# A change to a kernel

A Trainium2 kernel in raw Bass. Each change is traced through the code before it is run; then its result is given, and at the end why.

## The inputs

From the reference program:

~~~python
D_MODEL = 1024
BATCH = 1
SEQ = 128
DEPTH = 2
DEC_BATCH = 1
DEC_SEQ = 512
PAST_LEN = 128
GRID_W = 64
HEAD_DIM = 64
H_A = 4
H_B = 8
H_C = 8
KV_C = 2
NA_KH = 8
NA_KW = 16
ROPE_THETA = 10000.0
N_EXPERTS = 16
N_GROUPS = 4
EXPERTS_PER_GROUP = N_EXPERTS // N_GROUPS
TOP_K = 2
D_EXPERT = 256
Q_BLOCK = 128
N_BRANCH = 3
BRANCH_W = H_B * HEAD_DIM
LN_EPS = 1e-5
RMS_EPS = 1e-6
IN_SPLITS = (2 * H_A * HEAD_DIM, 2 * H_A * HEAD_DIM, H_A * 2 * HEAD_DIM,
             H_B * HEAD_DIM, H_B * HEAD_DIM, H_B * HEAD_DIM,
             H_C * HEAD_DIM, KV_C * HEAD_DIM, KV_C * HEAD_DIM)
V_PIECES = (2, 5, 8)
kernel_name = 'hybrid_diffusion_parallel_mixer_step'
~~~

The reference program's inputs, by name, type and shape:

~~~text
x_prompt: float32 [1, 128, 1024]
x_sample: float32 [1, 512, 1024]
c: float32 [1, 1024]
cache_a_k: float32 [1, 2, 128, 2, 4, 64]
cache_a_v: float32 [1, 2, 128, 4, 128]
cache_b_k: float32 [1, 2, 128, 8, 64]
cache_b_v: float32 [1, 2, 128, 8, 64]
cache_c_k: float32 [1, 2, 128, 2, 64]
cache_c_v: float32 [1, 2, 128, 2, 64]
c_ctx: float32 [1024]
w_mod: float32 [2, 1024, 6144]
b_mod: float32 [2, 6144]
w_in: float32 [2, 1024, 3840]
w_gate: float32 [2, 1024, 3072]
b_gate: float32 [2, 3072]
lam: float32 [2, 4, 64]
a_subln: float32 [2, 128]
rpb: float32 [2, 8, 15, 31]
c_qnorm: float32 [2, 64]
c_knorm: float32 [2, 64]
w_br: float32 [2, 3, 512, 1024]
w_o: float32 [2, 1024, 1024]
ln_g: float32 [2, 2, 1024]
ln_b: float32 [2, 2, 1024]
w_router: float32 [1024, 16]
router_bias: float32 [16]
moe_w1: float32 [2, 16, 1024, 256]
moe_w3: float32 [2, 16, 1024, 256]
moe_w2: float32 [2, 16, 256, 1024]
~~~

## The kernel

This version passes the check below. Parts that the changes do not touch are left out, as marked.

~~~python
import math
import numpy as np
import concourse.bass as bass
from concourse import mybir
from contextlib import ExitStack
D = 1024
KB = D // 128
DEPTH = 2
LAT = 4
NT = LAT + 1
CTX = LAT
TOK = NT * 128
LTOK = LAT * 128
HD = 64
NE = 16
DE = 256
GRID_W, ROWS, NA_KW = 64, 8, 16
GW = GRID_W // LAT
# ... lines 19 to 52 left out
MOE0 = WALL.index(("w1", 0))
# ... lines 54 to 59 stand in the diff
    order = []
# ... lines 61 to 77 left out
PRELOADED = 3
# ... lines 79 to 97 left out
def loads_by(layer, i):
    first = PRELOADED if layer else 0
# ... lines 100 to 104 left out
def stores(layer, e, n):
    return layer * len(range(n, NB, 2)) + len(range(n, e, 2))
# ... lines 107 to 124 left out
def build_kernel(nc, A, OUT):
    f32, bf16, u32, i32 = mybir.dt.float32, mybir.dt.bfloat16, mybir.dt.uint32, mybir.dt.int32
    ALU, ACT, AX = mybir.AluOpType, mybir.ActivationFunctionType, mybir.AxisListType
    ctx = ExitStack()
    def sb(name, shape):
        return ctx.enter_context(nc.sbuf_tensor(name, shape, f32))
    sems = []
    def sem(name):
        s = ctx.enter_context(nc.semaphore(name))
        sems.append(s)
        return s
    with ctx:
# ... lines 137 to 139 left out
        ident = sb("ident", [128, 128])
# ... lines 141 to 155 left out
        nlam = sb("nlam", [128, 1])
# ... lines 157 to 163 stand in the diff
        idx = ctx.enter_context(nc.sbuf_tensor("idx", [128, NE + 1], u32))
        yrow = ctx.enter_context(nc.sbuf_tensor("yrow", [128, 2, NT], u32))
        ovi = ctx.enter_context(nc.sbuf_tensor("ovi", [128, EXTRA + 1], i32))
        small_i = sb("small_i", [128, 2])
# ... lines 168 to 173 left out
        small = sb("small", [128, 64])
        R = sb("R", [128, 27136])
        def area(start, size):
            return R[:, start:start + size]
        QT = area(0, 2560).rearrange("p (b t) -> p b t", b=4)
        KT = area(2560, 3072).rearrange("p (s t) -> p s t", s=4)
        V = area(5632, 3072).rearrange("p (t e) -> p t e", t=6)
        P = area(8704, 2560).rearrange("p (s a k) -> p s a k", s=2, a=2)
        oT = area(11264, 2560).rearrange("p (b t) -> p b t", b=4)
        PT = area(13824, 1280).rearrange("p (a k) -> p a k", a=2)
        MB = area(15104, 2560).rearrange("p (s k) -> p s k", s=2)
# ... lines 185 to 198 left out
        lnst = area(26112, 16 * NT).rearrange("p (t a) -> p t a", t=NT)
# ... lines 200 to 208 left out
        ovq = area(12960, 6 * 64).rearrange("p (a c) -> p a c", a=6)
# ... lines 210 to 221 left out
        zf = zT[:].rearrange("p k t -> p (k t)")
        xg = zf[:, 0:3072].rearrange("p (s n) -> p s n", s=3)
        xgT = zf[:, 3072:5120].rearrange("p (s k t) -> p s k t", s=2, k=KB)
        ysb = area(0, 2048).rearrange("p (s n) -> p s n", s=2)
        he = area(2048, 512).rearrange("p (s m t) -> p s m t", s=2, m=2)
        sig = area(2560, 256).rearrange("p (m t) -> p m t", m=2)
        hot = area(10240, 640).bitcast(bf16).rearrange("p (s t n) -> p s t n", s=2, t=NT)
        slot_w = area(2816, NB * NE).rearrange("p (b e) -> p b e", b=NB)
# ... lines 230 to 240 stand in the diff
        score_all = ps[:, 0:4, :].rearrange("p b n -> p (b n)")
        pair_score = score_all[:, 0:1792].rearrange("p (a n) -> p a n", a=2)[:, :, 0:640]
# ... lines 243 to 248 stand in the diff
        ident_in, xt_in = sem("identity_loaded"), [sem(f"x_tile_loaded_{t}") for t in range(NT)]
# ... lines 250 to 253 left out
        count_in = sem("counting_loaded")
# ... lines 255 to 263 left out
        a_n, v_first = sem("normed_x_ready"), sem("x_centred")
# ... lines 265 to 270 left out
        v_chain = sem("dve_chain")
# ... lines 272 to 274 left out
        mrow_out = sem("mod_rows_stored")
# ... lines 276 to 281 stand in the diff
        pe_rank, pe_idx, pe_xg = sem("ranks_counted"), sem("slots_filled"), sem("tokens_transposed")
        v_h2, v_rt, v_hot, v_idx, v_nmr = sem("h2_ready"), sem("chosen_ready"), sem("slot_onehot_ready"), sem("slot_tokens_ready"), sem("mean_ready")
        v_yrow, v_ov = sem("output_rows_ready"), sem("extra_blocks_ready")
# ... lines 285 to 290 left out
        a_gsel, v_y = sem("latent_gate_taken"), sem("expert_output_kept")
# ... lines 292 to 295 left out
        v_lam, v_x = sem("lambda_dots"), sem("x_final")
# ... lines 297 to 303 left out
            def step(self, ins, s, wait=True):
                ins.then_inc(s, 1)
                self.n[s.num] = self.n.get(s.num, 0) + 1
                if wait:
                    self.eng.wait_ge(s, self.n[s.num])
# ... lines 309 to 340 left out
        def chunk_banks(c):
            br, kind, i, n = c
# ... lines 343 to 369 left out
        MB_ZERO = (256, 896)
# ... lines 371 to 384 left out
        def scale_power(pool, ch, t):
            pool.wait_ge(v_lnv, t + 1)
            ch.step(nc.gpsimd.tensor_tensor(lnst[:, t, 15:16], small[:, 32 + t:33 + t], half[:, 0:1], ALU.pow), g_rs)
# ... lines 388 to 396 left out
        def mod_columns(ch, src):
# ... lines 398 to 402 left out
            term = small[:, 40:56].rearrange("p (k v) -> p k v", v=2)
            gain, offset = (lncol[:, a, :].unsqueeze(2).to_broadcast([128, KB, 2]) for a in range(2))
# ... lines 405 to 415 stand in the diff
            for t in range(4):
                fetch_outputs(pool, t)
            scale_power(pool, ch, 0)
            fetch_outputs(pool, 4)
            for t in range(1, NT):
                scale_power(pool, ch, t)
# ... lines 422 to 431 left out
        def keep_gated(ch, e, w, s):
            ch.step(nc.vector.scalar_tensor_tensor(ysb[:, e % 2, :], flat(4, 1024), w, gsel[e % 2], ALU.mult, ALU.mult), s)
# ... lines 434 to 441 left out
        for layer in range(DEPTH):
            pieces, n_pieces = STREAM[layer], len(STREAM[layer])
            last_layer = layer + 1 == DEPTH
            tail_slots = [slot_of(layer, i) for i in range(n_pieces - 3, n_pieces)]
            with nc.Block() as block:
                @block.sync
                def _(sp):
                    if layer == 0:
                        sp.dma_start(cs[:], A["cs"]).then_inc(cs_in, 16)
                        sp.dma_start(sel[:], A["sel"]).then_inc(sel_in, 16)
                    def slot_free(i):
                        j = held_by(layer, i)
                        if j is not None:
                            by_dve, count = taken_by(layer, j)
                            sp.wait_ge(v_freed if by_dve else freed, count)
                    def load(i, lay, at):
                        s = slot_of(layer, i)
                        sp.dma_start(ring[:, s, :], A["wall"][lay, at]).then_inc(full[s], 16)
                    if layer:
                        for t in range(NT):
                            sp.wait_ge(yt_in[t], 32)
                    for i in range(PRELOADED if layer else 0, n_pieces - 3):
                        slot_free(i)
                        lay, what = pieces[i]
                        load(i, lay, WALL.index(what))
                    sp.wait_ge(v_ov, 1)
                    first = sp.value_load(ovi[0:1, 0:1], min_val=0, max_val=3 * (NE - 1))
                    for n, i in enumerate(range(n_pieces - 3, n_pieces)):
                        slot_free(i)
                        load(i, layer, first + (MOE0 + n))
                    if last_layer:
                        sp.dma_start(rowsF[:], A["last_rows"]).then_inc(last_rows_in, 16)
                    if not last_layer:
                        for n in range(PRELOADED):
                            slot_free(n_pieces + n)
                            lay, what = STREAM[layer + 1][n]
                            load(n_pieces + n, lay, WALL.index(what))
                    last = n_pieces + (0 if last_layer else PRELOADED)
                    for i in range(last - SLOTS, last):
                        sp.wait_ge(full[slot_of(layer, i)], 16 * loads_by(layer, i))
                @block.gpsimd
                def _(pool):
                    ch = Chain(pool)
# ... lines 485 to 491 stand in the diff
                        pool.wait_ge(y_init, 16 * len(range(1, EXTRA, 4)))
                        fetch_and_scale(pool, ch, layer - 1)
                    def powers(dst, src):
                        ch.step(nc.gpsimd.tensor_tensor(dst, src, half[:, 0:dst.shape[1]], ALU.pow), g_sq)
                    def load_bias(b):
                        pool.dma_start(WB[:], A["bias"][layer, 2 * b:2 * b + 2].rearrange("s p r u -> p s r u")).then_inc(bias_in, 16)
# ... lines 498 to 507 left out
                    for br in range(3):
# ... lines 509 to 511 left out
                        elif layer:
                            for t in range(NT):
                                pool.wait_ge(a_n, t + 1)
                            pool.dma_start(A["x_state"].rearrange("t p n -> p t n"), x[:]).then_inc(x_out, 16)
                        pool.dma_start(KT[:, 0:ns, 640:768], A["cache_kT"][layer, br][:, 0:ns, :]).then_inc(cache_k_in, 16)
                        pool.dma_start(V[:, 5, 0:vw], A["cache_v"][layer, br][:, 0:vw]).then_inc(cache_v_in, 16)
                        if br == 1:
                            if layer == 0:
                                pool.wait_ge(consts_in, 16 * len(names))
# ... lines 521 to 526 stand in the diff
                        for c in CHUNKS[br]:
# ... lines 528 to 534 left out
                            if typ == "k" and turned(c):
                                pool.wait_ge(a_copy, AU.index(PU.index((br, c, units(c) - 1))) + 1)
                                pool.dma_start(OUT["bk"][layer].rearrange("p (b t) -> p b t", b=4), KT[:, :, LTOK:TOK]).then_inc(new_k_out, 16)
# ... lines 538 to 565 left out
                    pool.dma_start(rows[:], A["rows"][layer]).then_inc(rows_in, 16)
                    pool.wait_ge(mrow_out, 16 * 2 * STRIPS)
                    def spread(dst, q, s):
                        for v in range(2):
                            pool.dma_start(dst[:, v, :], A["mrows"][v, q].partition_broadcast(128)).then_inc(s, 16)
# ... lines 571 to 575 left out
                    if not last_layer:
                        pool.wait_ge(v_z, 3 * KB)
                        pool.dma_start(par[:], A["par"][layer + 1]).then_inc(next_par_in, 16)
# ... lines 579 to 581 left out
                    def gather(e, s):
                        pool.indirect_dma_start(out=xg[:, s, :], out_offset=None, in_=A["h_rows"],
                                                in_offset=bass.IndirectOffsetOnAxis(ap=idx[:, e:e + 1], axis=0)).then_inc(xg_in[s], 16)
                    pool.wait_ge(h_out[0], 16 * ((NT + 1) // 2))
                    pool.wait_ge(h_out[1], 16 * (NT // 2))
                    def gather_weights(e):
                        if e >= 3:
                            pool.wait_ge(v_y, e - 2)
                        pool.indirect_dma_start(out=slot_w[:, e, :], out_offset=None, in_=A["comb"],
                                                in_offset=bass.IndirectOffsetOnAxis(ap=idx[:, e:e + 1], axis=0)).then_inc(wg_in[e % 3], 16)
# ... lines 592 to 602 left out
                    for n in range(3):
                        pool.wait_ge(wg_in[n], 16 * len(range(n, NB, 3)))
# ... lines 605 to 608 left out
                    if layer == 0:
                        pool.wait_ge(count_in, 16)
# ... lines 611 to 615 left out
                    if not last_layer:
                        pool.wait_ge(next_par_in, 16)
# ... lines 618 to 624 stand in the diff
                    by_pe = [i for i in range(n_pieces) if not summed_by_dve(layer, i)]
                    def take(kind, j=0):
                        i = by_pe[piece[0] + j]
                        assert pieces[i][1][0] == kind, (pieces[i], kind)
# ... lines 629 to 661 left out
                    def transpose_x(t, bank):
# ... lines 663 to 666 left out
                        else:
                            pe.wait_ge(a_n, t + 1)
# ... lines 669 to 988 left out
                    for t in range(NT):
                        last = nc.tensor.matmul(ps[:, 4, 256:256 + NE], ones[:], selbf[:, t, :], start=t == 0, stop=t == NT - 1)
                    last.then_inc(pe_rank, 1)
                    def fill_slots(e):
# ... lines 993 to 1000 stand in the diff
                        if e:
# ... lines 1002 to 1013 left out
                    def expert_out(e, w):
                        pe.wait_ge(v_he, e + 1)
                        if e:
                            pe.wait_ge(v_y, e)
# ... lines 1018 to 1025 left out
                    for e in range(NB):
# ... lines 1027 to 1040 left out
                        if e + 3 < NB:
# ... lines 1042 to 1047 stand in the diff
                    ch = Chain(act)
                    def gate_lambda():
                        act.wait_ge(v_lam, 2)
                        ch.step(nc.scalar.activation(small[:, 2:4], small[:, 0:2], ACT.Exp), a_lam)
# ... lines 1052 to 1061 left out
                    def store_mod(g):
                        for j in range(STRIPS):
                            q, half_row = divmod(STRIPS * (g - 1) + j, 2)
                            act.dma_start(A["mrows"][:, q, 512 * half_row:512 * half_row + 512], modraw[32 * j:32 * j + 2, :]).then_inc(mrow_out, 16)
                        n_stored[0] += 1
                    def modulate(t):
                        v = int(t == CTX)
                        for k in range(KB // 2 if layer else KB):
# ... lines 1070 to 1074 left out
                            ch.step(nc.scalar.activation(hT[:, k, 128 * t:128 * t + 128], src, ACT.Identity, scale=modcol[:, KB + k, v:v + 1],
                                                         bias=modcol[:, k, v:v + 1]), a_hT)
                    def norm_tile(t):
                        act.wait_ge(v_nmr, t + 1)
                        ch.step(nc.scalar.activation(x[:, t, :], x[:, t, :], ACT.Identity, scale=lnst[:, t, 15:16], bias=lnst[:, t, 14:15]), a_n)
                    if layer == 0:
                        act.dma_start(ident[:], A["ident"]).then_inc(ident_in, 16)
                        for t in range(NT):
                            act.dma_start(x[:, t, :], A["x"][t]).then_inc(xt_in[t], 16)
                        act.dma_start(par[:], A["par"][0]).then_inc(par_in, 16)
# ... lines 1085 to 1103 left out
                    def keep_unit(q):
                        br, c, t = PU[QU[q]]
                        act.wait_ge(pe_tp, q + 1)
                        nb = 2 if c == 7 else 4
# ... lines 1108 to 1112 left out
                    def project(br):
                        if br == 2:
                            act.wait_ge(new_k_out, 32)
                        for c in CHUNKS[br]:
                            for t in range(units(c)):
# ... lines 1118 to 1121 left out
                                if i in AU:
# ... lines 1123 to 1136 left out
                                    elif turned(c):
                                        b, part = divmod(t, 2)
                                        dst, src = (QT if c == 3 else KT)[:, b, 320 * part:320 * part + 320], ps[:, bank_of(i), 0:320]
# ... lines 1140 to 1179 left out
                    def exps(br, i):
# ... lines 1181 to 1188 left out
                        for a in range(2):
                            dst = P[:, i % 2, a, 0:w]
# ... lines 1191 to 1193 left out
                    def keep_probs(br, i, cs_):
                        for c in cs_:
# ... lines 1196 to 1198 left out
                            if i and br == 0:
                                dst, src = PT[:, 0, :], flat(3, 640)
                            else:
                                w = 512 if i == 0 or br == 2 else width(br, lat(i)[1])
                                dst, src = PT[:, c, 0:w], ps[:, 3 + c, 0:w]
                            ch.step(nc.scalar.copy(dst, src), a_pt)
                    def keep_out(u):
                        act.wait_ge(pe_at, u + 1)
                        src = ps[:, 3, :]
                        dst = oT[:, :, 512:640] if u == 0 else oT[:, u - 1, 0:512]
# ... lines 1209 to 1222 left out
                    for br in range(3):
# ... lines 1224 to 1230 left out
                        if layer == 0 and br == 0:
                            for lo in range(NE + 1, NE + EXTRA, 4):
                                n = min(4, NE + EXTRA - lo)
                                act.dma_start(A["y_rows"][lo:lo + n], A["x"][0:n]).then_inc(y_init, 16)
# ... lines 1235 to 1239 left out
                    def store_h2(t):
                        act.wait_ge(v_h2, t + 1)
                        act.dma_start(A["h_rows"][128 * t:128 * t + 128, :], h2[:, t % 2, :]).then_inc(h_out[t % 2], 16)
# ... lines 1243 to 1245 left out
                    for t in range(NT):
                        act.dma_start(x[:, t, :], (A["x_state"] if layer else A["x"])[t]).then_inc(xt_in[t], 16)
# ... lines 1248 to 1266 left out
                    def store_output(e):
                        act.wait_ge(v_y, e + 1)
                        act.dma_start(A["y_rows"][e], ysb[:, e % 2, :]).then_inc(y_out[e % 2], 16)
                    keep_tokens(0)
                    act.wait_ge(v_w, 1)
                    act.dma_start(A["comb"].rearrange("(t p) e -> p t e", p=128), route[:, 7]).then_inc(w_out, 16)
                    gates_ready = 2 + 10 + 2 + (2 if layer else 0)
# ... lines 1274 to 1287 stand in the diff
                    V_ = nc.vector
# ... lines 1289 to 1323 left out
                    if layer == 0:
# ... lines 1325 to 1337 left out
                        lambdas()
# ... lines 1339 to 1345 stand in the diff
                        lambdas()
                        for t in range(NT + 1):
                            if t:
                                negated_mean(t - 1)
                            if t < NT:
                                dve.wait_ge(yt_in[t], 32)
# ... lines 1352 to 1381 left out
                    def unit(i):
# ... lines 1383 to 1402 left out
                        if c == 6:
                            dst = tok[:, q % 2, :].rearrange("p (h d) -> p h d", d=HD)
                        else:
                            both = tok[:, q % 2, 0:256].rearrange("p (h a d) -> p h a d", h=2, a=2)
                            dst = both[:, :, 0, :]
# ... lines 1408 to 1441 left out
                    def next_partials(s):
                        k, v = divmod(s - 1, 2)
# ... lines 1444 to 1449 stand in the diff
                            ins = V_.tensor_scalar(next_acc[v], w, c, None, ALU.mult)
# ... lines 1451 to 1647 left out
                    def op2(dst, a, b, op):
                        ch.step(V_.tensor_tensor(dst, a, b, op), v_chain)
                    def wide(a, n):
                        return a.to_broadcast([128, NT, n])
                    turned_, selv, m_, val, gap, lost = (plane(k) for k in range(6))
# ... lines 1653 to 1677 left out
                    both, w_, rank1, rk1, er = (plane(k) for k in (6, 7, 8, 9, 11))
# ... lines 1679 to 1683 left out
                    def slot_onehot(e):
                        if e >= 2:
                            dve.wait_ge(pe_idx, e - 1)
                        if e == NE:
                            further_ranks(ch, 0)
                            ch.step(V_.tensor_tensor(hot[:, e % 2], route[:, 13, :, 0:1].to_broadcast([128, NT, 128]),
                                                     iota1[:].unsqueeze(1).to_broadcast([128, NT, 128]), ALU.is_equal), v_hot)
                            return
                        ch.step(V_.tensor_tensor(hot[:, e % 2], rk1[:, :, e:e + 1].to_broadcast([128, NT, 128]),
                                                 iota1[:].unsqueeze(1).to_broadcast([128, NT, 128]), ALU.is_equal), v_hot)
# ... lines 1694 to 1699 stand in the diff
                    slot_tokens(0)
# ... lines 1701 to 1711 left out
                    flag, pos, pos2, code = (ovq[:, k, :] for k in range(2, 6))
                    ch.step(V_.tensor_scalar(n_e, ps[:, 4, 256:256 + NE], 1.0, None, ALU.add), v_chain)
                    ch.step(V_.tensor_scalar(rank1, rank, 1.0, None, ALU.add), v_rank)
                    nb = BLOCKS - 1
# ... lines 1716 to 1729 left out
                    for k in range(2):
                        if k == 0:
                            ch.step(V_.tensor_scalar(c3, ebase[:, 1, :].unsqueeze(2).to_broadcast([128, NE, nb]), 3.0, None, ALU.mult), v_chain)
                        else:
                            op2(c3, thr[:, 0:nb].unsqueeze(1).to_broadcast([128, NE, nb]), thr[:, 0:nb].unsqueeze(1).to_broadcast([128, NE, nb]), ALU.max)
                            ch.step(V_.tensor_scalar(c3, c3, -1.0, None, ALU.add), v_chain)
# ... lines 1736 to 1749 stand in the diff
                    ch.step(V_.reduce_max(T[0][:, :, 1:2], val, axis=AX.X), v_chain)
                    op2(T[0][:, :, 0:1], T[0][:, :, 0:1], T[0][:, :, 1:2], ALU.subtract)
# ... lines 1752 to 1757 left out
                    def keep_output(e):
# ... lines 1759 to 1764 left out
                        if stores(layer, e, e % 2):
                            dve.wait_ge(y_out[e % 2], 16 * stores(layer, e, e % 2))
# ... lines 1767 to 1794 left out
            with nc.If(n_extra > 1):
                with nc.Fori(1, n_extra) as j:
                    with nc.Block() as block:
                        @block.sync
                        def _(sp):
                            first = sp.value_load(ovi[0:1, bass.ds(j, 1)], min_val=0, max_val=3 * (NE - 1))
                            for n, s in enumerate(tail_slots):
                                sp.dma_start(ring[:, s, :], A["wall"][layer, first + (MOE0 + n)]).then_inc(full[s], 16)
                            for s in tail_slots:
                                sp.wait_ge(full[s], 16)
                        @block.gpsimd
                        def _(pool):
                            pool.wait_ge(v_idx, 1)
                            pool.indirect_dma_start(out=xg[:, 0, :], out_offset=None, in_=A["h_rows"],
                                                    in_offset=bass.IndirectOffsetOnAxis(ap=idx[:, NE:NE + 1], axis=0)).then_inc(xg_in[0], 16)
                            pool.indirect_dma_start(out=slot_w[:, NE, :], out_offset=None, in_=A["comb"],
# ... lines 1811 to 1822 stand in the diff
                                last = nc.tensor.transpose(ps[:, 2 + k // 4, 128 * (k % 4):128 * (k % 4) + 128],
                                                           xg[:, 0, 128 * k:128 * k + 128], ident[:])
                            last.then_inc(pe_xg, 1)
                            pe.wait_ge(a_xg, 1)
                            for n, s in enumerate(tail_slots[0:2]):
                                pe.wait_ge(full[s], 16)
                                w = ring[:, s, :].rearrange("p (k n) -> p k n", k=KB)
                                for m in range(2):
                                    for k in range(KB):
                                        last = nc.tensor.matmul(ps[:, 0, 128 * (2 * n + m):128 * (2 * n + m) + 128], w[:, k, 128 * m:128 * m + 128],
                                                                xgT[:, 0, k, :], start=k == 0, stop=k == KB - 1)
                            last.then_inc(pe_h, 1)
                            pe.wait_ge(v_he, 1)
                            pe.wait_ge(full[tail_slots[2]], 16)
                            w = ring[:, tail_slots[2], :].rearrange("p (m n) -> p m n", m=2)
                            for n in range(2):
# ... lines 1839 to 1844 stand in the diff
                            nc.scalar.copy(xgT[:, 0].rearrange("p k t -> p (k t)"), flat(2, 1024)).then_inc(a_xg, 1)
                            act.wait_ge(pe_h, 1)
# ... lines 1847 to 1855 stand in the diff
                            further_ranks(ch, bass.ds(j, 1))
# ... lines 1857 to 1863 stand in the diff
                            dve.wait_ge(a_esg, 1)
                            bank = ps[:, 0, :].rearrange("p (j m t) -> p j m t", j=2, m=2)
                            ch.step(nc.vector.scalar_tensor_tensor(sig, sig, 1.0, bank[:, 0], ALU.add, ALU.mult), v_chain)
                            ch.step(nc.vector.scalar_tensor_tensor(he[:, 0], sig, 0.5, bank[:, 1], ALU.mult, ALU.mult), v_he)
                            dve.wait_ge(wg_in[0], 16)
                            extra_weight(ch)
# ... lines 1870 to 1877 stand in the diff
            def _(sp):
                for t in range(NT):
                    sp.wait_ge(v_x, t + 1)
                    sp.dma_start(OUT["y"][t], x[:, t, :]).then_inc(x_out, 16)
                sp.wait_ge(x_out, 16 * NT)
# ... lines 1883 to 1904 stand in the diff
                    ch.step(nc.vector.tensor_scalar(small[:, 32 + t:33 + t], lnst[:, t, 13:14], 1.0 / D, LN_EPS, ALU.mult, ALU.add), v_lnv)
                def centred(t):
                    ch.step(nc.vector.scalar_tensor_tensor(x[:, t, :], x[:, t, :], lnst[:, t, 14:15], rowsF[:, 0, :], ALU.add, ALU.mult), v_chain)
                def scaled(t):
                    dve.wait_ge(g_rs, t + 1)
                    ch.step(nc.vector.scalar_tensor_tensor(x[:, t, :], x[:, t, :], lnst[:, t, 15:16], rowsF[:, 1, :], ALU.mult, ALU.add), v_x)
                dve.wait_ge(last_rows_in, 16)
                summed(0)
                for t in range(NT):
                    if t == 0:
                        summed(1)
                    variance(t)
                    centred(t)
                    if t + 2 < NT:
                        summed(t + 2)
                    scaled(t)
# ... lines 1921 to 1932 left out
    return (np.ascontiguousarray(a.transpose(1, 0, 2).astype(np.float32)) for a in (c, s))
# ... lines 1934 to 1947 left out
def lay_out(i):
    f = np.float32
    L = DEPTH
# ... lines 1951 to 1966 left out
    a["rbias"] = np.broadcast_to(i["router_bias"], (128, NE))
# ... lines 1968 to 1978 stand in the diff
        return w.reshape(-1, 128, n1 - n0).transpose(1, 0, 2).reshape(128, -1)
    wall = np.empty((L, len(WALL), 128, PIECE), f)
# ... lines 1981 to 2036 left out
    for b in range(4):
        for m in range(2):
            lo = 64 * m
# ... lines 2040 to 2049 left out
    bias = np.empty((L, 8, ROWS, GW, ROWS, 3 * GW), f)
# ... lines 2051 to 2055 left out
def kernel(**inputs):
    import concourse.bacc as bacc
    from concourse.bass_utils import run_bass_kernel_spmd
    arrays = {"in_" + k: v for k, v in lay_out({k: np.asarray(v) for k, v in inputs.items()}).items()}
    f32 = mybir.dt.float32
    nc = bacc.Bacc("TRN2", target_bir_lowering=False, num_devices=1)
# ... lines 2062 to 2068 stand in the diff
              "bv": (DEPTH, 128, 512), "ck": (DEPTH, 128, 128), "cv": (DEPTH, 128, 128)}
    OUT = {k: nc.dram_tensor("out_" + k, s, f32, kind="ExternalOutput").ap() for k, s in shapes.items()}
    build_kernel(nc, A, OUT)
# ... lines 2072 to 2079 left out
~~~

## The check

Each version is built for the chip and then run in the instruction-level simulator with its race detector on. The run must end, and the outputs must be finite and agree with the reference within bounds. A version can fail by a data race, a semaphore race, a deadlock, NaN or inf, wrong values, a read of memory that it has not written, or a refusal by the build. The simulator fills memory that was never written with NaN and refuses most reads of bytes that still belong to an earlier tile.

## Change 1, to the kernel above

~~~diff
--- before.py
+++ after.py
@@ -54,6 +54,9 @@
 BLOCKS = TOK // 128
 EXTRA = (2 * TOK - 1) // 128
 NB = NE + 1
+ZERO_ROW = (NE + EXTRA) * 128
+UNFILLED = 4096.0
+EARLY = 2
 def mods_behind(n):
     return [(g, k) for g in (1, 2) for k in range(sum(MOD_ORDER[g - 1][:n]), sum(MOD_ORDER[g - 1][:n + 1]))]
 def stream(layer):
@@ -157,7 +160,7 @@
         modcol = sb("modcol", [128, 16, 2])
         lt = ctx.enter_context(nc.sbuf_tensor("lt", [128, 128], bf16))
         ones = ctx.enter_context(nc.sbuf_tensor("ones", [128, 128], bf16))
-        tokid = ctx.enter_context(nc.sbuf_tensor("tokid", [128, NT, 2], bf16))
+        tokid = ctx.enter_context(nc.sbuf_tensor("tokid", [128, NT, 3], bf16))
         selbf = ctx.enter_context(nc.sbuf_tensor("selbf", [128, NT, NE], bf16))
         iota1 = sb("iota1", [128, 128])
         ebase = sb("ebase", [128, 2, NE])
@@ -230,11 +233,16 @@
         extra_w = area(2816 + NB * NE, NE + 1)
         in_ctx = area(2816 + NB * NE + 32, 2 * NB).rearrange("p (v b) -> p v b", v=2)
         gsel = [area(4096, 1024), area(17920, 1024)]
+        own_tokens = area(3200, TOK).rearrange("p (t n) -> p t n", t=NT)
+        further_tokens = area(17920, TOK).rearrange("p (t n) -> p t n", t=NT)
+        last_second = [area(8192, 1024), area(9216, 1024), area(13824, 1024), area(14848, 1024), zf[:, 2048:3072]]
         Y2 = area(8704, 5120).rearrange("p (t n) -> p t n", t=NT)
         ps = ctx.enter_context(nc.psum_tensor("ps", [128, 8, 512], f32))
         rowsF = area(24064, 2048).rearrange("p (a n) -> p a n", a=2)
         def raw_logits(t):
             return ps[:, 5, 128:128 + NE] if t == CTX else ps[:, 4, NE * t:NE * t + NE]
+        def end_banks(t):
+            return (4, 5) if t % 2 else (6, 7)
         def flat(bank, n):
             return ps[:, bank:bank + 2, :].rearrange("p b n -> p (b n)")[:, 0:n]
         sg = [zT[:], SG, SG]
@@ -243,6 +251,8 @@
         bank_score = score_all.rearrange("p (a n) -> p a n", a=2)[:, :, 0:512]
         y_init = ctx.enter_context(nc.semaphore("output_rows_filled"))
         y_out = [ctx.enter_context(nc.semaphore(f"expert_outputs_stored_{n}")) for n in range(2)]
+        y1_last = [ctx.enter_context(nc.semaphore(f"first_outputs_added_{t}")) for t in range(NT)]
+        y2_last = [ctx.enter_context(nc.semaphore(f"second_outputs_gathered_{t}")) for t in range(NT)]
         last_rows_in = ctx.enter_context(nc.semaphore("last_rows_loaded"))
         full = [sem(f"piece_loaded_{s}") for s in range(SLOTS)]
         freed, v_freed = sem("pieces_used_by_pe"), sem("pieces_used_by_dve")
@@ -276,6 +286,8 @@
         g1_in, g_in, g2_in = sem("first_gate_loaded"), sem("modulation_rows_loaded"), sem("second_gate_loaded")
         h_out = [sem("expert_inputs_stored_0"), sem("expert_inputs_stored_1")]
         extra_out = sem("extra_outputs_stored")
+        zero_out, v_own = sem("zero_row_stored"), sem("block_tokens_ready")
+        pe_end, pe_more, v_more = sem("outputs_summed_by_pe"), sem("further_outputs_summed"), sem("further_outputs_added")
         xg_in = [sem(f"tokens_gathered_{s}") for s in range(3)]
         yt_in = [sem(f"outputs_gathered_{t}") for t in range(NT)]
         a_xg, a_ln = sem("expert_input_kept"), sem("x_scaled")
@@ -405,11 +417,22 @@
             ch.step(nc.vector.tensor_tensor(term, scale, offset, ALU.mult), v_chain)
             ch.step(nc.vector.tensor_tensor(shift, shift, term, ALU.add), v_chain)
             ch.step(nc.vector.tensor_tensor(scale, scale, gain, ALU.mult), v_mod)
-        y_all = A["y_rows"].rearrange("b p n -> (b p) n")
+        y_all = A["y_all"]
         def fetch_outputs(pool, t):
             first, second = (bass.IndirectOffsetOnAxis(ap=yrow[:, k, t:t + 1], axis=0) for k in range(2))
             pool.indirect_dma_start(out=x[:, t, :], out_offset=None, in_=y_all, in_offset=first, compute_op=ALU.add).then_inc(yt_in[t], 16)
             pool.indirect_dma_start(out=Y2[:, t, :], out_offset=None, in_=y_all, in_offset=second).then_inc(yt_in[t], 16)
+        def fetch_last(pool, t):
+            first, second = (bass.IndirectOffsetOnAxis(ap=yrow[:, k, t:t + 1], axis=0) for k in range(2))
+            pool.indirect_dma_start(out=last_second[t], out_offset=None, in_=y_all, in_offset=second).then_inc(y2_last[t], 16)
+            pool.indirect_dma_start(out=x[:, t, :], out_offset=None, in_=y_all, in_offset=first, compute_op=ALU.add).then_inc(y1_last[t], 16)
+        def block_tokens(ch, dst, counted):
+            ch.step(nc.vector.tensor_scalar(small_i[:, 1:2], counted[:, 2:3], UNFILLED, 1.0 - UNFILLED, ALU.mult, ALU.add), v_chain)
+            ch.step(nc.vector.tensor_tensor(small_i[:, 1:2], small_i[:, 1:2], small_i[:, 0:1], ALU.add), v_chain)
+            ch.step(nc.vector.tensor_scalar(small[:, 56:56 + NT], iota1[:, 0:NT], -128.0, 128.0, ALU.mult, ALU.add), v_chain)
+            ch.step(nc.vector.tensor_tensor(small[:, 56:56 + NT], small[:, 56:56 + NT], small_i[:, 1:2].to_broadcast([128, NT]), ALU.add), v_chain)
+            ch.step(nc.vector.tensor_tensor(dst, small[:, 56:56 + NT].unsqueeze(2).to_broadcast([128, NT, 128]),
+                                            iota1[:].unsqueeze(1).to_broadcast([128, NT, 128]), ALU.is_equal), v_own)
         def fetch_and_scale(pool, ch, layer):
             for n in range(2):
                 pool.wait_ge(y_out[n], 16 * stores(layer, NB, n))
@@ -485,7 +508,7 @@
                     if layer == 0:
                         ch.step(nc.gpsimd.memset(half[:], -0.5), g_half)
                         pool.wait_ge(pe_mod, 1)
-                        pool.dma_start(zf[:, 0:256 + 2 * NT], A["counting"]).then_inc(count_in, 16)
+                        pool.dma_start(zf[:, 0:256 + 3 * NT], A["counting"]).then_inc(count_in, 16)
                         for n, t in names:
                             pool.dma_start(t[:], A[n]).then_inc(consts_in, 16)
                     else:
@@ -521,6 +544,9 @@
                             load_bias(0)
                             for lo in MB_ZERO:
                                 ch.step(nc.gpsimd.memset(MB[:, :, lo:lo + 128], 0.0), g_zero)
+                            if layer == 0:
+                                zero_row = y_all[ZERO_ROW:ZERO_ROW + 1, :].rearrange("r (p n) -> (r p) n", p=8)
+                                pool.dma_start(zero_row, MB[0:8, 0, MB_ZERO[0]:MB_ZERO[0] + 128]).then_inc(zero_out, 16)
                             for g in range(LAT):
                                 masked_bias(0, g)
                             load_bias(1)
@@ -618,7 +644,16 @@
                     pool.wait_ge(g2_in, 32)
                     for s in range(3):
                         pool.wait_ge(xg_in[s], 16 * len(range(s, NB, 3)))
+                    if layer == 0:
+                        pool.wait_ge(zero_out, 16)
                     pool.dma_reset(all_sems)
+                    if last_layer:
+                        for n in range(2):
+                            pool.wait_ge(y_out[n], 16 * stores(layer, NE, n))
+                        pool.wait_ge(v_x, NT)
+                        pool.wait_ge(v_yrow, 2)
+                        for t in range(EARLY):
+                            fetch_last(pool, t)
                 @block.tensor
                 def _(pe):
                     piece, owed, waited = [0], [0], set()
@@ -993,8 +1028,9 @@
                         pe.wait_ge(v_hot, e + 1)
                         if e:
                             pe.wait_ge(v_idx, e)
+                        w = 3 if e == NE else 2
                         for t in range(NT):
-                            last = nc.tensor.matmul(ps[:, 6, 0:2], hot[:, e % 2, t, :], tokid[:, t, :], start=t == 0, stop=t == NT - 1)
+                            last = nc.tensor.matmul(ps[:, 6, 0:w], hot[:, e % 2, t, :], tokid[:, t, 0:w], start=t == 0, stop=t == NT - 1)
                         last.then_inc(pe_idx, 1)
                     def transpose_tokens(e):
                         pe.wait_ge(xg_in[e % 3], 16 * (e // 3 + 1))
@@ -1042,6 +1078,12 @@
                             fill_slots(e + 3)
                     expert_out(NB - 1, take("w2"))
                     used(1)
+                    if last_layer:
+                        pe.wait_ge(v_own, 1)
+                        pe.wait_ge(v_y, NB)
+                        for n in range(2):
+                            nc.tensor.matmul(ps[:, end_banks(0)[n], :], own_tokens[:, 0, :], ysb[:, NE % 2, 512 * n:512 * n + 512],
+                                             start=True, stop=False, skip_group_check=True)
                     assert piece[0] == len(by_pe)
                 @block.scalar
                 def _(act):
@@ -1274,14 +1316,15 @@
                     for e in range(NB):
                         if e + 1 < NB:
                             keep_tokens(e + 1)
+                        if e:
+                            store_output(e - 1)
                         act.wait_ge(pe_h, e + 1)
                         if e:
                             act.wait_ge(v_he, e)
                         ch.step(nc.scalar.activation(sig.rearrange("p m t -> p (m t)"), ps[:, e % 2, 0:256], ACT.Tanh, scale=0.5), a_esg)
-                        if e:
-                            store_output(e - 1)
                         slot_gate(act, ch, e, gates_ready)
-                    store_output(NB - 1)
+                    if not last_layer:
+                        store_output(NB - 1)
                 @block.vector
                 def _(dve):
                     ch = Chain(dve)
@@ -1339,7 +1382,7 @@
                         dve.wait_ge(count_in, 16)
                         ch.step(V_.tensor_copy(lt[:], zf[:, 0:128]), v_chain)
                         ch.step(V_.tensor_copy(ones[:], zf[:, 128:256]), v_chain)
-                        ch.step(V_.tensor_copy(tokid[:].rearrange("p t k -> p (t k)"), zf[:, 256:256 + 2 * NT]), v_chain)
+                        ch.step(V_.tensor_copy(tokid[:].rearrange("p t k -> p (t k)"), zf[:, 256:256 + 3 * NT]), v_chain)
                         dve.wait_ge(consts_in, 16 * len(names))
                         ch.step(V_.tensor_scalar(rbias[:], rbias[:], 0.5, None, ALU.add), v_chain)
                     else:
@@ -1444,6 +1487,7 @@
                         i = pieces.index((layer + 1, ("mod", 0, k)))
                         if s == 1:
                             dve.wait_ge(new_k_out, 16 * 3)
+                            dve.wait_ge(zero_out, 16)
                         dve.wait_ge(full[slot_of(layer, i)], 16 * loads_by(layer, i))
                         w, c = ring[:, slot_of(layer, i), :], cs[:, k, v:v + 1]
                         if k == 0:
@@ -1694,6 +1738,8 @@
                     def slot_tokens(e):
                         dve.wait_ge(pe_idx, e + 1)
                         ch.step(V_.reduce_sum(small_i[:, 0:1], ps[:, 6, 0:2], axis=AX.X), v_chain)
+                        if e == NE and last_layer:
+                            block_tokens(ch, own_tokens, ps[:, 6, 0:3])
                         ch.step(V_.tensor_copy(idx[:, e:e + 1], small_i[:, 0:1]), v_idx)
                         context_flags(ch, e)
                     slot_onehot(0)
@@ -1736,14 +1782,18 @@
                         op2(t1, t0, code.unsqueeze(1).to_broadcast([128, EXTRA, 64]), ALU.mult)
                         ch.step(V_.reduce_sum(ovf[:, k, 0:EXTRA].unsqueeze(2), t1, axis=AX.X), v_chain)
                     ch.step(V_.tensor_copy(ovi[:], ovf[:, 0]), v_ov)
-                    delta = ovq[:, 5, 0:NE]
-                    of1 = [v.rearrange("p (e b) -> p e b", b=nb)[:, :, 0] for v in (a, flag)]
-                    op2(delta, of1[0], of1[1], ALU.subtract)
-                    op2(delta, delta, ebase[:, 1, :], ALU.subtract)
-                    ch.step(V_.tensor_scalar(delta, delta, float(NE - 1), 128.0, ALU.add, ALU.mult), v_chain)
                     op2(er, rank1, ebase[:, 0, :].unsqueeze(1).to_broadcast([128, NT, NE]), ALU.add)
                     ch.step(V_.tensor_scalar(rank1, rank1, 128.0, None, ALU.is_gt), v_chain)
-                    op2(rank1, rank1, delta.unsqueeze(1).to_broadcast([128, NT, NE]), ALU.mult)
+                    if last_layer:
+                        ch.step(V_.tensor_scalar(val, er, -1.0, float(ZERO_ROW), ALU.mult, ALU.add), v_chain)
+                        op2(rank1, rank1, val, ALU.mult)
+                    else:
+                        delta = ovq[:, 5, 0:NE]
+                        of1 = [v.rearrange("p (e b) -> p e b", b=nb)[:, :, 0] for v in (a, flag)]
+                        op2(delta, of1[0], of1[1], ALU.subtract)
+                        op2(delta, delta, ebase[:, 1, :], ALU.subtract)
+                        ch.step(V_.tensor_scalar(delta, delta, float(NE - 1), 128.0, ALU.add, ALU.mult), v_chain)
+                        op2(rank1, rank1, delta.unsqueeze(1).to_broadcast([128, NT, NE]), ALU.mult)
                     op2(er, er, rank1, ALU.add)
                     op2(val, er, both, ALU.mult)
                     ch.step(V_.reduce_sum(T[0][:, :, 0:1], val, axis=AX.X), v_chain)
@@ -1811,12 +1861,16 @@
                                                     in_offset=bass.IndirectOffsetOnAxis(ap=idx[:, NE:NE + 1], axis=0)).then_inc(wg_in[0], 16)
                             pool.wait_ge(xg_in[0], 16)
                             pool.wait_ge(wg_in[0], 16)
+                            if last_layer:
+                                for t in range(EARLY):
+                                    pool.wait_ge(y1_last[t], 16)
+                                    pool.wait_ge(y2_last[t], 16)
                             pool.dma_reset(all_sems)
                         @block.tensor
                         def _(pe):
                             pe.wait_ge(v_hot, 1)
                             for t in range(NT):
-                                last = nc.tensor.matmul(ps[:, 6, 0:2], hot[:, 0, t, :], tokid[:, t, :], start=t == 0, stop=t == NT - 1)
+                                last = nc.tensor.matmul(ps[:, 1, 0:3], hot[:, 0, t, :], tokid[:, t, :], start=t == 0, stop=t == NT - 1)
                             last.then_inc(pe_idx, 1)
                             pe.wait_ge(xg_in[0], 16)
                             for k in range(KB):
@@ -1839,6 +1893,15 @@
                                 for m in range(2):
                                     last = nc.tensor.matmul(ps[:, 4 + n, :], he[:, 0, m, :], w[:, m, 512 * n:512 * n + 512], start=m == 0, stop=m == 1)
                             last.then_inc(pe_e, 1)
+                            if last_layer:
+                                pe.wait_ge(v_own, 1)
+                                pe.wait_ge(v_y, 1)
+                                for t in range(NT):
+                                    if t:
+                                        pe.wait_ge(v_more, t)
+                                    for n in range(2):
+                                        last = nc.tensor.matmul(ps[:, 2 + n, :], further_tokens[:, t, :], ysb[:, 1, 512 * n:512 * n + 512], start=True, stop=True)
+                                    last.then_inc(pe_more, 1)
                         @block.scalar
                         def _(act):
                             act.wait_ge(pe_xg, 1)
@@ -1847,9 +1910,10 @@
                             nc.scalar.activation(sig.rearrange("p m t -> p (m t)"), ps[:, 0, 0:256], ACT.Tanh, scale=0.5).then_inc(a_esg, 1)
                             act.wait_ge(v_G, 1)
                             nc.scalar.activation(gsel[NE % 2], G2[:, 0, :], ACT.Copy, scale=in_ctx[:, 1, NE:NE + 1]).then_inc(a_gsel, 1)
-                            act.wait_ge(v_y, 1)
-                            act.dma_start(A["y_rows"][NE + j], ysb[:, 0, :]).then_inc(extra_out, 16)
-                            act.wait_ge(extra_out, 16)
+                            if not last_layer:
+                                act.wait_ge(v_y, 1)
+                                act.dma_start(A["y_rows"][NE + j], ysb[:, 0, :]).then_inc(extra_out, 16)
+                                act.wait_ge(extra_out, 16)
                         @block.vector
                         def _(dve):
                             ch = Chain(dve)
@@ -1857,7 +1921,9 @@
                             ch.step(nc.vector.tensor_tensor(hot[:, 0], route[:, 13, :, 0:1].to_broadcast([128, NT, 128]),
                                                             iota1[:].unsqueeze(1).to_broadcast([128, NT, 128]), ALU.is_equal), v_hot)
                             dve.wait_ge(pe_idx, 1)
-                            ch.step(nc.vector.reduce_sum(small_i[:, 0:1], ps[:, 6, 0:2], axis=AX.X), v_chain)
+                            ch.step(nc.vector.reduce_sum(small_i[:, 0:1], ps[:, 1, 0:2], axis=AX.X), v_chain)
+                            if last_layer:
+                                block_tokens(ch, further_tokens, ps[:, 1, 0:3])
                             ch.step(nc.vector.tensor_copy(idx[:, NE:NE + 1], small_i[:, 0:1]), v_idx)
                             for v, op in enumerate((ALU.is_ge, ALU.is_lt)):
                                 ch.step(nc.vector.tensor_scalar(in_ctx[:, v, NE:NE + 1], small_i[:, 0:1], float(LTOK), None, op), (v_chain, v_G)[v])
@@ -1870,8 +1936,17 @@
                             dve.wait_ge(a_gsel, 1)
                             slot_gates(ch, NE)
                             dve.wait_ge(pe_e, 1)
-                            dve.wait_ge(y_out[NE % 2], 16 * stores(layer, NB, NE % 2))
-                            keep_gated(ch, NE, extra_w[:, NE:NE + 1], v_y)
+                            if last_layer:
+                                dve.wait_ge(y_out[1], 16 * stores(layer, NE, 1))
+                                ch.step(nc.vector.scalar_tensor_tensor(ysb[:, 1, :], flat(4, 1024), extra_w[:, NE:NE + 1], gsel[NE % 2], ALU.mult, ALU.mult), v_y)
+                                for t in range(NT):
+                                    dve.wait_ge(pe_more, t + 1)
+                                    if t < EARLY:
+                                        dve.wait_ge(y1_last[t], 16)
+                                    ch.step(nc.vector.tensor_tensor(x[:, t, :], x[:, t, :], flat(2, 1024), ALU.add), v_more)
+                            else:
+                                dve.wait_ge(y_out[NE % 2], 16 * stores(layer, NB, NE % 2))
+                                keep_gated(ch, NE, extra_w[:, NE:NE + 1], v_y)
                     nc.all_engine_barrier(sems_to_clear=all_sems)
         with nc.Block() as block:
             @block.sync
@@ -1883,22 +1958,43 @@
             @block.gpsimd
             def _(pool):
                 ch = Chain(pool)
-                fetch_and_scale(pool, ch, DEPTH - 1)
+                for t in range(EARLY, NT):
+                    if t == NT - 1:
+                        scale_power(pool, ch, 0)
+                    fetch_last(pool, t)
+                for t in range(1, NT):
+                    scale_power(pool, ch, t)
                 pool.dma_reset(all_sems)
+            @block.tensor
+            def _(pe):
+                for t in range(NT):
+                    if t >= 2:
+                        pe.wait_ge(v_nmr, t - 1)
+                    if t:
+                        for n in range(2):
+                            nc.tensor.matmul(ps[:, end_banks(t)[n], :], own_tokens[:, t, :], ysb[:, NE % 2, 512 * n:512 * n + 512],
+                                             start=True, stop=False, skip_group_check=True)
+                    pe.wait_ge(y2_last[t], 16)
+                    for n in range(2):
+                        last = nc.tensor.matmul(ps[:, end_banks(t)[n], :], ident[:], last_second[t][:, 512 * n:512 * n + 512],
+                                                start=False, stop=True, skip_group_check=True)
+                    last.then_inc(pe_end, 1)
             @block.scalar
             def _(act):
                 ch = Chain(act)
                 def squares(t):
                     act.wait_ge(v_nmr, t + 1)
-                    ch.step(nc.scalar.activation(Y2[:, t, :], x[:, t, :], ACT.Square, bias=lnst[:, t, 14:15], accum_out=lnst[:, t, 13:14]), a_n)
+                    ch.step(nc.scalar.activation(area(5120, 1024), x[:, t, :], ACT.Square, bias=lnst[:, t, 14:15], accum_out=lnst[:, t, 13:14]), a_n)
                 for t in range(NT):
                     squares(t)
             @block.vector
             def _(dve):
                 ch = Chain(dve)
                 def summed(t):
-                    dve.wait_ge(yt_in[t], 32)
-                    ch.step(nc.vector.scalar_tensor_tensor(x[:, t, :], x[:, t, :], 1.0, Y2[:, t, :], ALU.mult, ALU.add, accum_out=lnst[:, t, 12:13]), v_chain)
+                    dve.wait_ge(y1_last[t], 16)
+                    dve.wait_ge(pe_end, t + 1)
+                    lo = end_banks(t)[0]
+                    ch.step(nc.vector.scalar_tensor_tensor(x[:, t, :], x[:, t, :], 1.0, flat(lo, 1024), ALU.mult, ALU.add, accum_out=lnst[:, t, 12:13]), v_chain)
                     ch.step(nc.vector.tensor_scalar(lnst[:, t, 14:15], lnst[:, t, 12:13], -1.0 / D, None, ALU.mult), v_nmr)
                 def variance(t):
                     dve.wait_ge(a_n, t + 1)
@@ -1968,11 +2064,11 @@
     a["tie"] = np.broadcast_to(np.where(np.arange(4)[None, :] < np.arange(4)[:, None], 0.0, TIE).astype(f).reshape(16), (128, 16))
     a["iota1"] = np.broadcast_to(np.arange(1, 129).astype(f), (128, 128))
     a["ebase"] = np.broadcast_to(np.stack([np.arange(NE) * 128 - 1, np.arange(NE)]).astype(f), (128, 2, NE))
-    counting = np.ones((128, 256 + 2 * NT), f)
+    counting = np.ones((128, 256 + 3 * NT), f)
     counting[:, 0:128] = np.arange(128)[:, None] < np.arange(128)[None]
     for t in range(NT):
-        counting[:, 256 + 2 * t] = np.arange(128)
-        counting[:, 257 + 2 * t] = 128 * t
+        counting[:, 256 + 3 * t] = np.arange(128)
+        counting[:, 257 + 3 * t] = 128 * t
     a["counting"] = counting
     def kparts(w, n0, n1):
         w = w[:, n0:n1]
@@ -2062,7 +2158,8 @@
     A = {k[3:]: nc.dram_tensor(k, v.shape, f32, kind="ExternalInput").ap() for k, v in arrays.items()}
     A["x_state"] = nc.dram_tensor("x_state", (NT, 128, D), f32, kind="Internal").ap()
     A["h_rows"] = nc.dram_tensor("h_rows", (TOK, D), f32, kind="Internal").ap()
-    A["y_rows"] = nc.dram_tensor("y_rows", (NE + EXTRA, 128, D), f32, kind="Internal").ap()
+    A["y_all"] = nc.dram_tensor("y_all", (ZERO_ROW + 1, D), f32, kind="Internal").ap()
+    A["y_rows"] = A["y_all"][0:ZERO_ROW, :].rearrange("(b p) n -> b p n", p=128)
     A["comb"] = nc.dram_tensor("comb", (TOK, NE), f32, kind="Internal").ap()
     A["mrows"] = nc.dram_tensor("mrows", (2, 4, D), f32, kind="Internal").ap()
     shapes = {"y": (NT, 128, D), "ak": (DEPTH, 128, 512), "av": (DEPTH, 128, 512), "bk": (DEPTH, 128, 512),
~~~

### Trace

1. Hunks in order.
- Constants: `EXTRA` = 1279 // 128 = 9, `ZERO_ROW` = 25 * 128 = 3200, `UNFILLED` 4096, `EARLY` 2.
- `tokid` grows to 3 columns.
- New views: `own_tokens` R[3200:3840], `further_tokens` R[17920:18560], and five `last_second` areas. `end_banks` gives (6,7) for even tiles and (4,5) for odd.
- New semaphores: `y1_last`, `y2_last` (outside `sems`), `zero_out`, `v_own`, `pe_end`, `pe_more`, `v_more`.
- New helpers `fetch_last` and `block_tokens`. The zero row is stored from MB. Pool gets a tail with early fetches.
- `fill_slots` takes three columns for NE. PE gets a tail into banks 6,7.
- ACT stores output e-1 before the tanh of e, and skips the last store in the last layer.
- DVE: `tokid` copy, a `zero_out` wait, `block_tokens`, and row numbers sent to the zero row.
- Extra loop: counting moves to bank 1, and further sums use banks 2,3. The final block is rebuilt. The host widens `counting`; DRAM `y_all` has 3201 rows.

2. Are the counting columns right? The host writes columns 256+3t = p and 257+3t = 128t, leaving 258+3t at 1. For t=4 these are 268, 269, 270, and the width is 271. The DMA and the copy both use 256+3*NT. The values 0..127, multiples of 128 up to 512, and 1 are exact in bf16. Layer block NE writes `ps[:, 6, 0:3]` with w=3, so column 2 is written before `block_tokens` reads it. Other blocks read only 0:2.

3. `block_tokens` by hand: a filled slot with token 300 gets 4096 - 4095 = 1, plus 300 = 301. Adding 0, -128, -256, -384, -512 gives 301, 173, 45, -83, -211. Only t=2 equals a value in 1..128, namely 45, which is column 44, token 256+44 = 300. An empty slot gives -4095 and matches nothing. The [slot, token] matrix is the stationary operand and `ysb` [slot, 512] the moving one, so the result is [token, 512]. Each output fits one bank.

4. Are overlaps a fault? `slot_w` ends at 2816+272 = 3088, `extra_w` at 3105, `in_ctx` at 3154, and `gsel[0]` starts at 4096, so 3200..3840 is clear of them. `further_tokens` overlays `gsel[1]`. Is gsel[1] live in the extra loop? That loop uses `gsel[NE % 2]` = gsel[0], so no. `last_second[1]` ends at 10240, where `hot` begins. Some other tenants of 8192..10240, and any of small[:, 56:61], are in left-out lines and cannot be checked.

5. Zero row: the memset of MB columns 256 and 896 is a waited step. Then MB[0:8, 0, 256:384] goes to row 3200 as 8 x 128 elements. Who overwrites the source early? The visible guard is `dve.wait_ge(zero_out, 16)` next to the `new_k_out` wait. Pool also waits `zero_out` before the layer 0 reset, so layer 1 reads landed data.

6. Row numbers: `er` = 128e + rank for a zero-based rank. When rank+1 > 128, the added term is 3200 - er, giving 3200, the last legal row. Otherwise er stays. Numbers below 4096 are exact. Every token in an overflow block therefore reads zero from DRAM and must come from a matmul: block NE through `own_tokens`, the rest through `further_tokens`. Both are present. `val` is rewritten just after by `op2(val, er, both...)`.

7. Early fetch: `stores(1, 16, 0)` = 9+8 = 17 and `stores(1, 16, 1)` = 8+8 = 16. Layer 0 makes 9 and 8 stores, and layer 1 now makes 8 and 8. The waited totals, 272 and 256, are all the increments there are, so no later DMA can meet them in place of an earlier one. `v_x` NT and `v_yrow` 2 order x and the indices. These waits follow `dma_reset(all_sems)`. Does that clear values? The later `all_engine_barrier(sems_to_clear=all_sems)` is the stated clear. The Trainium skill does not say what the reset does.

8. PSUM banks 6,7: PE starts their sums after `v_own` 1 and `v_y` NB. All DVE reads of bank 6 in `block_tokens` precede `v_own`. In the extra loop the banks written are 1, 2-3, 0, 4-5, then 2-3, so 6,7 survive. By the Trainium skill's "PSUM" page, `first_mm` clears bits only in its own bank, so the later start=False identity matmul adds. `ysb[:, 0]` must also survive for tiles 1..4: the loop writes `ysb[:, 1]` after y_out[1] reaches 256.

9. Extra loop: further matmuls for t=0 follow `v_y`, which follows ACT's read of banks 2,3 through `a_xg`. For t=1..4 PE waits `v_more` t, so DVE has read the banks. DVE waits `y1_last[t]` for t 0 and 1 before touching x, and tiles 2..4 are fetched only after the barrier. Pool drains both early pairs before its reset. Later iterations see the same persistent 16, which is harmless because these are fetched once.

10. Final block, as a cycle question. PE t=0 waits y2_last[0], then pe_end 1; t=1 needs no v_nmr. DVE does summed(0), summed(1), then variance(0) after a_n 1, giving v_lnv 1. Pool has issued tiles 2 and 3, does scale_power(0), then issues tile 4. DVE summed(2) needs pe_end 3, and PE t=2 waits v_nmr 1, which is met. Tile 4 waits v_nmr 3, after summed(2) has read banks 6,7. Tile 3 waits v_nmr 2 for banks 4,5. scaled(1) waits g_rs 2, and Pool reaches it after fetch_last(4). The wait graph has no cycle. The squares go to R[5120:6144], clear of ysb and own_tokens. `last_second` 2, 3 and zf[2048:3072] are written after the barrier, when xg slot 2 is finished.

11. ACT order: at iteration e, `store_output(e - 1)` waits v_y e, and only then comes the tanh of e giving a_esg e+1. Could DVE need that tanh before keeping output e-1? expert_out(e-1) needs v_he e, fed by the tanh of e-1, already done. keep_output(e-1) needs gsel(e-1), also done in the previous iteration, and tokens e+1 are kept before the store. The remaining edge is DVE's own order: he(e) first would lock both engines, output(e-1) first would not. DVE's loop is in left-out lines, as is PE's. Printed lines show no cycle, and this stays the open risk.

12. The skipped last store leaves ACT without a wait on v_y 17; PE waits it and the barrier follows. `y_rows` is a view of y_all[0:3200], so 25 blocks index as before. The layer 0 loop still stores to NE + j.

13. Weighing: the arithmetic, counts and bank lifetimes close. The riskiest new access is the sum held open in banks 6,7 across the extra loop, closed by the move to `ps[:, 1, 0:3]`. The main doubt is the earlier ACT store against DVE's unseen order, which would be a deadlock. The forecast is that the version should pass.

Verdict before the run: it passes the check (chance of passing: 68 in 100).

### Result

The version passed the check. It also gave the right result on a Trainium2 chip.

## Why change 1 passed

A near version failed with a data race:

~~~text
RaceCondition: Single-core race (core 0)
WRITE(R) without proper synchronization with prior op READ(R) which is PE instruction #6173, but this WRITE is only synchronized with PE instructions through #6170.
Prior Instruction I-16908 :  PE Matmult wait:S[second_outputs_gathered_1]>=16 out=[dt.float32@ps_set+2048:[[4096, 128], [1, 512]]] in=[dt.float32@R_set+9216:[[27136, 128], [1, 512]], dt.float32@ident_set:[[128, 128], [1, 128]]] start_tensor_calc=False stop_tensor_calc=True tile_size=(128, 128) tile_position=(0, 0) 
[cut]
~~~

From that version to this one:

~~~diff
--- before.py
+++ after.py
@@ -1985,5 +1985,5 @@
                 def squares(t):
                     act.wait_ge(v_nmr, t + 1)
-                    ch.step(nc.scalar.activation(Y2[:, t, :], x[:, t, :], ACT.Square, bias=lnst[:, t, 14:15], accum_out=lnst[:, t, 13:14]), a_n)
+                    ch.step(nc.scalar.activation(area(5120, 1024), x[:, t, :], ACT.Square, bias=lnst[:, t, 14:15], accum_out=lnst[:, t, 13:14]), a_n)
                 for t in range(NT):
                     squares(t)
~~~

The place easiest to break is the scratch output of `squares` in the last block. `last_second` puts tile 0 at R[8192:9216] and tile 1 at R[9216:10240], and PE reads them there through the identity matmuls. `squares(0)` waits only `v_nmr` 1, which follows `pe_end` 1, so it is ordered after PE's reads of tile 0 and not of tile 1.

In the near version it wrote `Y2[:, 0, :]`, R[8704:9728], whose second half lies in tile 1's area. The message names a PE read at `R_set+9216` into `ps_set+2048`, which is bank 4, the first bank of `end_banks(1)`. The write was synchronized only through PE #6170, while the read is #6173: past two own-token matmuls, the first identity matmul of tile 1. The message's writer is cut off, but the output of `squares` is the only line that differs between the two versions. Of its five calls, only `squares(0)`, which waits `v_nmr` 1, is ordered after tile 0's reads alone.

Here the output is `area(5120, 1024)`, R[5120:6144]. That is clear of `ysb` (0 to 2048), `own_tokens` (3200 to 3840) and every `last_second` area, so `v_nmr` need not cover those reads. ACT rewrites its own scratch in queue order with waited steps. The rule, that an overwrite must be ordered after the other engine's read, comes from the message; the addresses come from the code.

The trace in hindsight. The forecast was right. Step 10 decided it, placing the squares in `R[5120:6144]`, but it compared them only with `ysb` and `own_tokens`. It never set them against `last_second`, the pair on which the near version raced.

Recounted: 17 and 16 stores give 272 and 256; row 3200 is the last of 3201; columns 268 to 270 hold the t=4 entries.

Step 11 rested on left-out DVE and PE loops, and step 4 on unseen tenants of 8192 to 10240 and of `small[:, 56:61]`. The pass settles both for the simulator, and the chip run gave the right result. Step 7 left open what `dma_reset` does; the result does not explain it.

To carry over. When buffers are laid over an old scratch area, compare every remaining scratch write in that block with each new buffer's address range, and check that its wait covers the other engine's reads of neighbouring tiles as well as its own.
